# A change to a kernel

A Trainium2 kernel in raw Bass. Each change is traced through the code before it is run; then its result is given, and at the end why.

## The inputs

From the reference program:

~~~python
D_MODEL = 1024
BATCH = 1
SEQ = 512
DEPTH = 1
MIX_WIDTH = D_MODEL
GMLP_WIDTH = MIX_WIDTH // 2
RWKV_WIDTH = MIX_WIDTH - GMLP_WIDTH
HEAD_DIM = 64
GMLP_HEADS = GMLP_WIDTH // HEAD_DIM
RWKV_HEADS = RWKV_WIDTH // HEAD_DIM
CHUNK = 128
DECAY_LORA = 32
ICLR_LORA = 32
GATE_LORA = 96
RWKV_PROJ = 3 * RWKV_WIDTH + DECAY_LORA + ICLR_LORA + GATE_LORA
IN_WIDTH = 2 * GMLP_WIDTH + RWKV_PROJ
N_GROUPS = 4
EXPERTS_PER_GROUP = 8
N_EXPERTS = N_GROUPS * EXPERTS_PER_GROUP
TOP_K = 2
EXPERT_HIDDEN = 512
MOE_BLOCK = 128
RMS_EPS = 1e-6
LN_EPS = 1e-5
GN_EPS = 64e-5
DEPTH_2 = 2
PLE_DIM = 256
N_EVEN = (DEPTH_2 + 1) // 2
N_ODD = DEPTH_2 // 2
SSD_HEADS = 16
SSD_HEAD_DIM = 64
SSD_INNER = SSD_HEADS * SSD_HEAD_DIM
SSD_GROUPS = 2
SSD_HPG = SSD_HEADS // SSD_GROUPS
SSD_STATE = 128
SSD_CONV = 4
SSD_CHUNK = 128
SSD_XBC = SSD_INNER + 2 * SSD_GROUPS * SSD_STATE
SC_DIM = 1024
SC_CONV = 3
MIX_IN = SSD_INNER + SSD_XBC + SSD_HEADS + 3 * SC_DIM
MIX_OUT = SSD_INNER + SC_DIM
def setup_inputs(seed=0):
    out = dict(first_inputs(seed))
    for name, value in second_inputs(seed + 1).items():
        if name != "x":
            out[name + "_2"] = value
    return out
def setup_inputs(seed=0):
    import zlib
    import numpy as np
    out = dict(_drawn_inputs(seed))
    spreads = {}
    factors = {'ada_b': 4.974,
     'norm1_g': 3.462,
     'gmlp_ln_w': 7.621,
     'gmlp_ln_b': 29.05,
     'gmlp_bs': 3.46,
     'rwkv_w2': 6.962,
     'rwkv_a0': 2.727,
     'rwkv_k_k': 26.138,
     'rwkv_k_a': 5.449,
     'rwkv_gn_w': 27.071,
     'rwkv_gn_b': 46.335,
     'norm2_g': 3.524,
     'router_group_b': 8.0,
     'router_expert_b': 22.628,
     'ssd_conv_b_2': 8.0,
     'ssd_d_2': 4.399,
     'ssd_norm_w_2': 29.595,
     'b_qkv_2': 8.0,
     'attn_sinks_2': 8.0,
     'b_o_2': 5.052,
     'b_ple_gate_2': 8.0}
    for name, (base, spread) in spreads.items():
        noise = np.random.default_rng([zlib.crc32(name.encode()), seed]).standard_normal(out[name].shape)
        drawn = base * np.exp(spread * noise) if base else spread * noise
        out[name] = jnp.asarray(drawn.astype(out[name].dtype))
    for name, factor in factors.items():
        out[name] = (out[name] * factor).astype(out[name].dtype)
    return out
~~~

## The kernel

This version passes the check below. Parts that the changes do not touch are left out, as marked.

~~~python
from contextlib import ExitStack
import numpy as np
import concourse.bass as bass
from concourse import mybir
ALU = mybir.AluOpType
ACT = mybir.ActivationFunctionType
AX = mybir.AxisListType
F32 = mybir.dt.float32
I32 = mybir.dt.int32
F32R = mybir.dt.float32r
P = 128
SEQ = 512
D = 1024
KT = D // P
NCH = SEQ // P
HD = 64
LEVELS = 7
RAW = 4
RING = 8
UNIT = 2048
N_EXP = 32
# ... lines 22 to 29 left out
FT = FF // P
# ... lines 31 to 98 left out
def dense_plan():
    plan = []
    def unit(group, nk, nc, fill):
# ... lines 102 to 109 left out
    for name, lo in (("zu", 0), ("r", 1024), ("k", 1536), ("v", 2048)):
        for j in range(2):
            mat((name, j), "w_in", 0, cols(lo + 256 * j, lo + 256 * j + 256))
    mat(("lora_wa",), "w_in", 0, cols(2560, 2624))
    mat(("lora_g",), "w_in", 0, cols(2624, 2720))
    for j in range(8, 24):
        mat(("ada", j), "ada_w", 0, cols(256 * j, 256 * j + 256))
# ... lines 117 to 132 left out
    def ffn(layer):
        for half in range(2):
            for j in GATE_TILES[half]:
                unit(("gu", layer, j), KT, 256, lambda a, j=j: np.concatenate(
                    [rows(a["w_ffn_gate_2"][layer], 0, 8, cols(P * j, P * j + P)),
                     rows(a["w_ffn_up_2"][layer], 0, 8, cols(P * j, P * j + P))], 2))
            for j in range(4):
                for k0, nk in HALF_UNITS[half]:
                    mat(("down", layer, half, j), "w_ffn_down_2", layer, cols(256 * j, 256 * j + 256), k0, nk)
# ... lines 142 to 150 left out
    for j in range(4):
        unit(("wo", j), KT, 256, lambda a, j=j: rows(
# ... lines 153 to 155 left out
PLAN, N_FIRST = dense_plan()
MOE_UNITS = 6 * N_EXP
SPLIT_UNITS = [i for i, p in enumerate(PLAN) if p[0][0] not in ("ada",)]
SPLIT_NO = {i: n for n, i in enumerate(SPLIT_UNITS)}
UNITS_OF = {}
for _i, (_g, _nk, _nc, _) in enumerate(PLAN):
    UNITS_OF.setdefault(_g, []).append((_i, _nk, _nc))
GROUPS = [g for g in dict.fromkeys(p[0] for p in PLAN) if g[0] not in ("ada", "zv")]
# ... lines 164 to 183 stand in the diff
    a += [("comb", m, h) for m in range(4) for h in range(2)] + [("ss", 3)]
    a += [("da_t",), ("last",)]
    a += [("bct", c) for c in range(4)] + [("xst", c, h) for c in range(4) for h in range(2)]
    a += [("cb", g) for g in range(2)]
    a += [("stt", c, g) for c in range(3) for g in range(2)]
    a += [("acs", 0), ("acs", 1)]
# ... lines 190 to 201 left out
AUX = aux_plan()
AUX_NO = {name: i for i, name in enumerate(AUX)}
assert len(AUX_NO) == len(AUX)
# ... lines 205 to 213 left out
PART_NO = {name: i for i, name in enumerate(act_split_plan())}
# ... lines 215 to 223 left out
        self.eng, self.sem, self.n = eng, sem, 0
# ... lines 225 to 228 left out
def last_unit(group):
    return UNITS_OF[group][-1][0]
def build(nc, x_t, params, w_dense, p_t, moe_gate, moe_up, moe_down, out_t, stop=None):
    ctx = ExitStack()
    with ctx:
        at_byte = [SBUF_AT]
        def sb(name, cols_):
            at = at_byte[0]
            at_byte[0] += -(-cols_ * 4 // 32) * 32
            return nc.alloc_sbuf_tensor_at(name, [P, cols_], F32, offset=at)
        sem = Named(nc, ctx)
# ... lines 240 to 244 left out
        mod = sb("mod", 48)
# ... lines 246 to 250 left out
        psA = ctx.enter_context(nc.psum_tensor("psA", [P, 4, 512], F32))
        ident, ones, blk = (masks[:, P * i:P * i + P] for i in range(3))
        strict_u = masks[:, 3 * P:4 * P]
        pair = masks[:, 3 * P:5 * P].rearrange("p (a t) -> p a t", a=2)
        level = [masks[:, (5 + i) * P:(6 + i) * P] for i in range(LEVELS)]
        def pc(name, j=None, n=1):
            lo, w = PCOL[name]
            return par[:, lo:lo + w] if j is None else par[:, lo + j:lo + j + n]
        def flat(lo, n):
            return arena[:, lo:lo + n]
# ... lines 261 to 266 left out
        RF, KF, VF, KKF, AF, CF, EF = (flat(o + 2048 * i, 2048) for i in range(7))
        LO = area(o + 14336, 3)
        sp = o + 14336 + 1536
        BTK, KTK, VTK, UU, SAS = (flat(sp + 512 * i, 512) for i in range(5))
        ST, T2 = flat(sp + 2560, 512), flat(sp + 3072, 512)
        VTOK = area(sp + 2816, 4)
        T1 = area(sp + 1536, 1)
        small = flat(sp + 4864, 512)
        AR = HF.rearrange("p (j c a t) -> p j c a t", j=4, c=4, a=2)
        def ring_of(u, nk, nco):
            lo = (u % RAW) * UNIT
            return ring[:, lo:lo + nk * nco].rearrange("p (k n) -> p k n", k=nk)
        def bank(name):
            return psA[:, AUX_NO[name] % 4, :]
        def dbank(group):
            return psD[:, GROUP_NO[group] % 2, :, :]
        def ready(eng, name):
            eng.wait_ge(sem("aux_ready"), AUX_NO[name] + 1)
        def freed(name):
            return sem(f"aux_free{AUX_NO[name] % 4}")
        def group_ready(eng, group):
            eng.wait_ge(sem("units_done"), last_unit(("zv",) if group[0] == "zv" else group) + 1)
        def group_freed(group):
            return sem(f"pair_free{GROUP_NO[group] % 2}")
        def loaded(eng, u):
            eng.wait_ge(sem(f"ring_full{u % RAW}"), 16 * (u // RAW + 1))
        def parts_of(u, nk, nco):
            lo = 2 * (SPLIT_NO[u] % 2) * UNIT
            return [ring_r[:, lo + UNIT * i:lo + UNIT * i + nk * nco].rearrange("p (k n) -> p k n", k=nk)
                    for i in range(2)]
        def area_r(lo, tiles):
            if (lo, tiles) not in rounded:
                rounded[lo, tiles] = nc.alloc_sbuf_tensor_at(f"rounded{lo}_{tiles}", [P, tiles * SEQ], F32R,
                                                             offset=arena_at + 4 * lo)
            return rounded[lo, tiles][:, :].rearrange("p (k t) -> p k t", k=tiles)
        def parts(hi, lo, tiles):
            return area_r(hi, tiles), area_r(lo, tiles)
# ... lines 304 to 313 left out
                self(last_unit(("zv",) if group[0] == "zv" else group) + 2)
        def part_ready(eng, name, k):
            eng.wait_ge(sem("x_lo"), PART_NO[(name, k)] + 1)
        def part_hi_ready(eng, name, k):
            eng.wait_ge(sem("x_hi"), PART_NO[(name, k)] + 1)
        g1_at, g2_at = ((RAW + 2 * (SPLIT_NO[last_unit((g,))] % 2)) * UNIT for g in ("lora_g", "lora_wa"))
# ... lines 320 to 326 stand in the diff
        AB = RF.rearrange("p (h a t) -> p h a t", h=8, a=2)
        AK = KKF.rearrange("p (h a t) -> p h a t", h=8, a=2)
        BLOCKS = N_EXP + MAX_OVER
        X0_P = parts(14336, 27648, 8)
        row_token = nc.dram_tensor("row_token", (BLOCKS * CAP, 1), F32, kind="Internal").ap()
        token_rows = nc.dram_tensor("token_rows", (SEQ, D), F32, kind="Internal").ap()
# ... lines 333 to 339 left out
        HT = flat(MB, 4096).rearrange("p (m d) -> p m d", m=4)
        msmall = flat(MB + 4096, 2560)
        at = [0]
        def take_small(n, *shape):
            lo = at[0]
            at[0] += n
            v = msmall[:, lo:lo + n]
# ... lines 347 to 362 left out
        XG = [flat(MB + 6656 + 1024 * i, 1024) for i in range(2)]
        XO = flat(MB + 8704, 1024)
        SG, HB, HO = (flat(MB + 10752 + 512 * i, 512) for i in range(3))
# ... lines 366 to 369 left out
        YS = [flat(MB + 12288 + 1024 * i, 1024) for i in range(2)]
        YG = [flat(MB + 14336 + 1024 * i, 1024) for i in range(4)]
# ... lines 372 to 393 left out
        def moe_sync(sp_):
            sp_.wait_ge(sem("units_done"), N_FIRST)
            with sp_.Fori(0, N_EXP // 4) as i:
                for s in range(4):
                    for j in range(6):
# ... lines 399 to 401 left out
                        dst, src = expert_unit(bass.ds(i * 4 + s, 1), j, slot_tile(v % RAW))
                        sp_.dma_start(dst, src).then_inc(sem(f"m_full{v % RAW}"), 16)
            for j in range(PARTS):
                sp_.wait_ge(sem("m_lo"), MOE_UNITS + j + 1)
                dst, src = expert_unit(slice(N_EXP - 1, N_EXP), j, slot_tile(j % RAW))
                sp_.dma_start(dst, src).then_inc(sem(f"m_full{j % RAW}"), 16)
# ... lines 408 to 411 left out
            with sp_.If(n_over > 0):
                for b in range(MAX_OVER):
                    ex = sp_.value_load(over_i[0:1, b:b + 1], min_val=0, max_val=N_EXP - 1)
                    for j in range(6):
                        dst, src = expert_unit(bass.ds(ex, 1), j, slot_tile(j))
                        sp_.dma_start(dst, src).then_inc(sem("o_weights"), 16)
                    sp_.wait_ge(sem("o_stored"), (b + 1) * 16)
        def moe_pool(pool, step):
# ... lines 420 to 446 left out
            for e in range(2, N_EXP + 2):
                buf = e % 2
                pool.wait_ge(sem("xt_ready"), e - 1)
                pool.indirect_dma_start(XG[buf], None, token_rows,
                                        bass.IndirectOffsetOnAxis(ap=idx[:, e:e + 1], axis=0))\
                    .then_inc(sem(f"xg_in{buf}"), 16)
# ... lines 453 to 472 left out
        def moe_act(act, step, root, ahead, x_hi):
# ... lines 474 to 480 left out
            for b in range(2):
                act.dma_start(spare[b:b + 1, :], ident[0:1, :]).then_inc(sem(f"y_stored{b}"), 16)
# ... lines 483 to 486 left out
            for m in range(4):
                for h in range(2):
                    n_ = ("ht", m, h)
                    ready(act, n_)
                    act.activation(HT[:, m, 512 * h:512 * h + 512], bank(n_), ACT.Copy).then_inc(freed(n_), 1)
                    act.wait_ge(freed(n_), AUX_NO[n_] // 4 + 1)
                act.dma_start(token_rows[P * m:P * m + P, :], HT[:, m, :]).then_inc(sem("rows_out"), 16)
            def x_copy(count, buf):
                act.wait_ge(sem("xt_ready"), count)
                act.activation(XEP[buf][0], x_banks, ACT.Copy).then_inc(sem("xe_hi"), 1)
            def m_cut(i, v):
                act.wait_ge(sem(f"m_full{v % RAW}"), (i * 6 + (v // RAW + 1)) * 16)
                act.wait_ge(sem("m_used"), i * 24 + (v + 1))
                act.activation(expert_parts(v)[0], slot_tile(v % RAW), ACT.Copy).then_inc(sem("m_hi"), 1)
            act.wait_ge(sem("idx_ready"), 1)
            act.wait_ge(sem("units_done"), N_FIRST)
# ... lines 503 to 507 left out
            with act.Fori(0, N_EXP // 4) as i:
                for s in range(4):
# ... lines 510 to 518 left out
                    act.activation(HTP[0][:, 0, :], h_bank, ACT.Copy).then_inc(sem("ht_hi"), 1)
# ... lines 520 to 523 left out
                    act.activation(YS[s % 2], y_banks, ACT.Copy).then_inc(sem("y_copied"), 1)
# ... lines 525 to 532 left out
            with act.If(n_over > 0):
                with act.Fori(0, MAX_OVER) as b:
                    act.wait_ge(sem("o_xt"), b + 1)
                    act.activation(XO, x_banks, ACT.Copy).then_inc(sem("o_xe"), 1)
# ... lines 537 to 539 left out
                    act.activation(YS[0], y_banks, ACT.Copy).then_inc(sem("o_ys"), 1)
# ... lines 541 to 553 left out
        def moe_vector(dve, step, take, inv_sqrt, ahead, x_lo):
# ... lines 555 to 558 left out
            take(("ss", 2), dve.tensor_scalar(small[:, :], bank(("ss", 2)), 1.0 / D, 1e-6, ALU.mult, ALU.add))
# ... lines 560 to 629 left out
            dve.tensor_copy(idx, bank(ix)[:, 0:BLOCKS]).then_inc(freed(ix), 1)
            dve.wait_ge(freed(ix), AUX_NO[ix] // 4 + 1)
# ... lines 632 to 636 left out
            def x_rest(count, buf):
                dve.wait_ge(sem("xe_hi"), count)
                dve.tensor_tensor(XEP[buf][1], x_banks, XEP[buf][0], ALU.subtract).then_inc(sem("xe_lo"), 1)
# ... lines 640 to 687 left out
            take(("ss", 3), dve.tensor_scalar(small[:, :], bank(("ss", 3)), 1.0 / D, 1e-6, ALU.mult, ALU.add))
# ... lines 689 to 698 left out
        def moe_tensor(pe, aux, filled, dense, colsum, product):
# ... lines 700 to 752 left out
            for n in range(4):
                pe.wait_ge(sem(f"aux_free{n}"), (AUX_NO[("idx",)] - n) // 4 + 1)
# ... lines 755 to 873 left out
        def second_act(act, step, root, ahead, x_hi):
            for j in range(8):
# ... lines 876 to 880 left out
                act.activation(GB[j % 2], dbank(g)[:, 0, :], ACT.Copy).then_inc(sem("sc_c"), 1)
                ahead.leave(g)
            for q in range(12):
# ... lines 884 to 887 left out
                dst = YS2[:, q, :] if q < 8 else BC[:, q - 8, :]
                act.activation(dst, dbank(g)[:, b, :], ACT.Identity, scale=pc("conv_w", 36 + q),
                               bias=pc("conv_b", q)).then_inc(sem("conv_a"), 1)
                act.wait_ge(sem("conv_b"), q + 1)
                act.activation(dst, dst, ACT.Silu).then_inc(sem("xbc_done"), 1)
# ... lines 893 to 897 left out
            act.activation(gain[0:16, 56:57], pc("a_log")[0:16], ACT.Exp).then_inc(sem("a_exp"), 1)
            for c in range(4):
                n_ = ("bct", c)
                ready(act, n_)
                act.activation(BTOK[:, c].rearrange("p g n -> p (g n)"), bank(n_)[:, 0:256], ACT.Copy)\
                   .then_inc(freed(n_), 1)
# ... lines 904 to 906 left out
            for h in range(16):
# ... lines 908 to 912 left out
                act.activation(CE[h % 4], bank(n_), ACT.Exp).then_inc(freed(n_), 1)
# ... lines 914 to 952 left out
            for layer in range(2):
                if layer == 1:
                    ahead.leave(("vv",))
                    for i in range(N_ATT + 4):
# ... lines 957 to 965 left out
                        if 2 <= i < N_ATT + 2:
# ... lines 967 to 972 left out
                            act.activation(PTB[k % 2][:, 0:2 * w], bank(n_)[:, 0:2 * w], ACT.Copy)\
                               .then_inc(freed(n_), 1)
                        if 3 <= i < N_ATT + 3:
# ... lines 976 to 979 left out
                            act.activation(OA[:, j, P * n:P * n + P], bank(n_)[:, 0:P], ACT.Copy)\
                               .then_inc(freed(n_), 1)
                    n_ = ("pv", N_ATT - 1)
                    act.wait_ge(freed(n_), AUX_NO[n_] // 4 + 1)
# ... lines 984 to 1036 left out
        def second_vector(dve, step, take, inv_sqrt, ahead, x_lo):
# ... lines 1038 to 1063 left out
            for q in range(12):
                g, b = ("xbc", q // 2), q % 2
                dst = YS2[:, q, :] if q < 8 else BC[:, q - 8, :]
# ... lines 1067 to 1100 left out
            last = acs.rearrange("h (c t) -> h c t", c=4)[:, :, P - 1]
# ... lines 1102 to 1155 left out
            for h in range(16):
# ... lines 1157 to 1166 left out
                dve.wait_ge(freed(n_), AUX_NO[n_] // 4 + 1)
# ... lines 1168 to 1201 left out
            def layer_norm(n):
# ... lines 1203 to 1209 left out
                dve.nop().then_inc(freed(m_), 1)
# ... lines 1211 to 1349 left out
        def second_tensor(pe, aux, filled, dense, colsum, weights, product, tile_of):
# ... lines 1351 to 1384 left out
            for c in range(4):
                n_ = ("bct", c)
                pe.wait_ge(freed(n_), AUX_NO[n_] // 4 + 1)
# ... lines 1388 to 1397 left out
            for j in range(8):
# ... lines 1399 to 1404 left out
                for o_ in range(2):
                    h = 2 * j + o_
                    for c in range(4):
                        cs = slice(P * c, P * c + P)
                        dst = out[HD * o_:HD * o_ + HD, cs]
# ... lines 1410 to 1419 left out
            for j in range(4):
                dense(("mix_out", j), lambda k: (YS_HI[k], YS_LO[:, k, :]),
                      at="ys" if j == 0 else None, order=lambda k: (k + 8) % 16)
# ... lines 1423 to 1435 left out
            for layer in range(2):
                if layer == 1:
# ... lines 1438 to 1443 left out
                    u, nk, nco = UNITS_OF[g][0]
# ... lines 1445 to 1450 left out
                    mm.then_inc(sem("units_done"), 1)
                    pe.wait_ge(sem("qkv"), 1)
                    for i in range(N_ATT + 3):
# ... lines 1454 to 1467 left out
                        if i >= 3:
# ... lines 1469 to 1473 left out
                            pe.wait_ge(freed(n_), AUX_NO[n_] // 4 + 1)
# ... lines 1475 to 1483 left out
                    pe.wait_ge(freed(n_), AUX_NO[n_] // 4 + 1)
# ... lines 1485 to 1487 left out
                for half in range(2):
                    for j in GATE_TILES[half]:
                        dense(("gu", layer, j), xr, at=("gu", layer) if j == 0 else None)
                    for j in range(4):
                        dense(("down", layer, half, j),
                              lambda k: (HID_P[0][:, k % HS, :], HID_P[1][:, k % HS, :]),
                              at=("hid", layer) if j == 0 else None, order=lambda k, half=half: FT // 2 * half + k)
# ... lines 1495 to 1505 left out
        def _(sp_):
            sp_.dma_start(XF, x_t).then_inc(sem("x_in"), 16)
            sp_.dma_start(par[:, :], params).then_inc(sem("par_in"), 16)
            def load(i):
                _, nk, nco, _ = PLAN[i]
                if i >= RAW:
                    if i - RAW in SPLIT_NO:
                        sp_.wait_ge(sem("w_lo"), SPLIT_NO[i - RAW] + 1)
                    else:
                        sp_.wait_ge(sem("units_done"), i - RAW + 1)
                lo = (i % RAW) * UNIT
                sp_.dma_start(ring[:, lo:lo + nk * nco], w_dense[i, :, 0:nk * nco])\
                   .then_inc(sem(f"ring_full{i % RAW}"), 16)
            for i in range(N_FIRST):
                load(i)
                if PLAN[i][0] == ("lora_g",):
                    for n, g in ((1, "lora_wa"), (0, "lora_g")):
                        at = g1_at if n == 0 else g2_at
                        sp_.wait_ge(sem("units_done"), last_unit((g,)) + 1)
                        sp_.dma_start(ring[:, at:at + UNIT], w_dense[len(PLAN) + n]).then_inc(sem(f"gm{n + 1}_in"), 16)
# ... lines 1526 to 1535 left out
        def _(pool):
# ... lines 1537 to 1543 left out
            step(pool.affine_select(out=ident, in_=ident, compare_op=ALU.is_equal, fill=0.0, base=0,
# ... lines 1545 to 1549 left out
            for i, m in enumerate(level):
# ... lines 1551 to 1570 left out
        def _(act):
# ... lines 1572 to 1577 left out
            def cut(n):
                u = SPLIT_UNITS[n]
                _, nk, nco, _ = PLAN[u]
                loaded(act, u)
                if n >= 2:
                    act.wait_ge(sem("units_done"), SPLIT_UNITS[n - 2] + 1)
                act.activation(parts_of(u, nk, nco)[0], ring_of(u, nk, nco), ACT.Copy).then_inc(sem("w_hi"), 1)
            ahead = Ahead(cut)
            ahead.limit = last_unit(("lora_g",))
            def x_hi(dst, src, **kw):
                act.activation(dst, src, ACT.Identity if kw else ACT.Copy, **kw).then_inc(sem("x_hi"), 1)
            act.wait_ge(sem("x_in"), 16)
# ... lines 1590 to 1595 stand in the diff
                act.activation(H[:, k, :], H[:, k, :], ACT.Identity, scale=gain[:, k:k + 1],
                               bias=mod[:, k:k + 1]).then_inc(sem("h1"), 1)
                act.wait_ge(sem("h1"), k + 1)
                x_hi(H_P[0][:, k, :], H[:, k, :])
            for h in range(2):
                ahead.enter(("zv", h))
# ... lines 1602 to 1611 left out
            root(small[:, 48:52])
            act.wait_ge(sem("omm"), 1)
            n = 0
            for name, buf in (("r", R), ("k", K), ("v", V)):
                for h in range(2):
                    ahead.enter((name, h))
                    group_ready(act, (name, h))
                    for b in range(2):
                        j = 2 * h + b
                        act.activation(buf[:, j, :], dbank((name, h))[:, b, :], ACT.Identity,
# ... lines 1622 to 1636 left out
            for j in range(4):
                ready(act, ("wl", j))
                act.activation(C[:, j, :], bank(("wl", j)), ACT.Sigmoid, bias=pc("w0", j))\
                   .then_inc(freed(("wl", j)), 1)
            for j in range(4):
                ready(act, ("al", j))
                act.activation(A[:, j, :], bank(("al", j)), ACT.Sigmoid, bias=pc("a0", j))\
                   .then_inc(freed(("al", j)), 1)
# ... lines 1645 to 1650 left out
            for k_, name in ((0, "exp_r"), (1, "exp_a"), (2, "exp_b")):
# ... lines 1652 to 1655 left out
                elif k_ == 1:
                    act.activation(CF, CF, ACT.Exp).then_inc(sem(name), 1)
                else:
                    act.activation(EF, EF, ACT.Exp, scale=-1.0).then_inc(sem(name), 1)
            for c in range(NCH):
                for nm, buf in (("bt", BTK), ("kt", KTK), ("vt", VTK)):
                    ready(act, (nm, c))
                    if c > 0:
                        ready(act, ("st", c - 1))
                    act.activation(buf, bank((nm, c)), ACT.Copy).then_inc(freed((nm, c)), 1)
                for lv in range(LEVELS):
                    for q in range(2):
# ... lines 1668 to 1673 stand in the diff
                act.activation(SAS, bank(("sa", c)), ACT.Copy).then_inc(freed(("sa", c)), 1)
                ready(act, ("y", c))
                act.activation(V[:, :, P * c:P * c + P],
                               bank(("y", c)).rearrange("p (j t) -> p j t", j=4), ACT.Copy)\
                   .then_inc(freed(("y", c)), 1)
            for j in range(4):
# ... lines 1680 to 1697 left out
        def _(dve):
# ... lines 1699 to 1705 left out
            def take(name, ins):
                ins.then_inc(freed(name), 1)
                dve.wait_ge(freed(name), AUX_NO[name] // 4 + 1)
            def cut(n):
                u = SPLIT_UNITS[n]
                _, nk, nco, _ = PLAN[u]
                hi, lo_ = parts_of(u, nk, nco)
                dve.wait_ge(sem("w_hi"), n + 1)
                dve.tensor_tensor(lo_, ring_of(u, nk, nco), hi, ALU.subtract).then_inc(sem("w_lo"), 1)
# ... lines 1715 to 1720 left out
            lo = PCOL["mu_r"][0]
            dve.tensor_scalar(gain[:, 8:23], par[:, lo:lo + 15], -1.0, 1.0, ALU.mult, ALU.add)\
               .then_inc(sem("omm"), 1)
            step(dve.tensor_scalar(gain[:, 24:28], pc("k_a"), -1.0, 1.0, ALU.mult, ALU.add))
            ready(dve, ("ss", 1))
            take(("ss", 1), dve.tensor_scalar(small[:, :], bank(("ss", 1)), 1.0 / D, 1e-6, ALU.mult, ALU.add))
            inv_sqrt(dve.nop(), small[:, :])
            ready(dve, ("mod",))
            take(("mod",), dve.tensor_tensor(mod[:, 0:16], bank(("mod",))[:, 0:16], pc("ada_b", 0, 16), ALU.add))
            step(dve.scalar_tensor_tensor(gain[:, 0:8], mod[:, 8:16], 1.0, pc("norm1_g"), ALU.add, ALU.mult))
            for k in range(KT):
                dve.tensor_tensor(H[:, k, :], X[:, k, :], small[:, :], ALU.mult).then_inc(sem("xn1"), 1)
# ... lines 1733 to 1749 left out
            for name, buf in (("r", R), ("k", K), ("v", V)):
                for h in range(2):
                    ahead.enter((name, h))
                    for b in range(2):
                        j = 2 * h + b
                        dve.wait_ge(sem("shift_a"), n + 1)
                        ins = dve.scalar_tensor_tensor(
# ... lines 1757 to 1784 left out
            for j in range(4):
                dve.wait_ge(freed(("al", j)), AUX_NO[("al", j)] // 4 + 1)
# ... lines 1787 to 1800 left out
            for j in range(4):
                ready(dve, ("bon", j))
                take(("bon", j), dve.tensor_tensor(YC[:, 4 + j, :], bank(("bon", j)), V[:, j, :], ALU.mult))
            step(dve.tensor_scalar(CF, CF, -float(np.exp(-0.5)), None, ALU.mult))
# ... lines 1805 to 1807 left out
            half = small[:, 64:80]
# ... lines 1809 to 1814 left out
            step(dve.tensor_tensor(cum, cum, half.unsqueeze(2).to_broadcast([P, 16, P]), ALU.subtract))
            dve.nop().then_inc(sem("cum"), 1)
            step(dve.tensor_tensor(CF, EF, CF, ALU.subtract))
# ... lines 1818 to 1837 left out
            for c in range(4):
# ... lines 1839 to 1842 left out
                take(n_, dve.tensor_tensor(t1, bank(n_).rearrange("p (j t) -> p j t", j=4), bs, ALU.add))
                step(dve.tensor_tensor(YC[:, 0:4, P * c:P * c + P], YC[:, 0:4, P * c:P * c + P], t1, ALU.mult))
            dve.nop().then_inc(sem("ya"), 1)
            for c in range(NCH):
                for q in range(4):
                    for nm, buf in (("ab", AB), ("ak", AK)):
                        pass
                for nm, buf in (("ab", AB), ("ak", AK)):
                    for q in range(4):
                        n_ = (nm, c, q)
                        ready(dve, n_)
                        if c > 0:
                            ready(dve, ("y", c - 1))
                        take(n_, dve.tensor_tensor(
# ... lines 1857 to 1897 stand in the diff
                    fac = gain[:, 32:48].rearrange("p (j c) -> p j c", c=4)[:, :, c:c + 1]\
                        .to_broadcast([P, 4, P])
                    stv = ST.rearrange("p (j v) -> p j v", j=4)
                    t1v = T2[:, :].rearrange("p (j v) -> p j v", j=4)
                    psv = bank(n_).rearrange("p (j v) -> p j v", j=4)
                    blkb = blk.unsqueeze(1).to_broadcast([P, 4, P])
                    dve.wait_ge(sem("chunk_gain"), 1)
                    take(n_, dve.tensor_tensor(t1v, psv, blkb, ALU.mult))
# ... lines 1906 to 1909 left out
            for c in range(NCH):
                dve.wait_ge(freed(("y", c)), AUX_NO[("y", c)] // 4 + 1)
            for j in range(4):
                n_ = ("gnm", j)
                ready(dve, n_)
                take(n_, dve.scalar_tensor_tensor(E[:, j, :], bank(n_), -1.0 / HD, V[:, j, :], ALU.mult, ALU.add))
                dve.nop().then_inc(sem("gn_c"), 1)
            for j in range(4):
                n_ = ("gnv", j)
                ready(dve, n_)
                take(n_, dve.tensor_scalar(T1[:, 0, :], bank(n_), 1.0 / HD, 64e-5, ALU.mult, ALU.add))
                inv_sqrt(dve.nop(), T1[:, 0, :])
                step(dve.tensor_tensor(E[:, j, :], E[:, j, :], T1[:, 0, :], ALU.mult))
                step(dve.tensor_scalar(E[:, j, :], E[:, j, :], pc("gn_w", j), pc("gn_b", j), ALU.mult, ALU.add))
                step(dve.tensor_tensor(YC[:, 4 + j, :], YC[:, 4 + j, :], E[:, j, :], ALU.add))
            for j in range(4):
                n_ = ("gg", j)
                ready(dve, n_)
                take(n_, dve.tensor_tensor(YC[:, 4 + j, :], YC[:, 4 + j, :], bank(n_), ALU.mult))
# ... lines 1929 to 1933 left out
            for h in range(4):
                ahead.enter(("w_out", h))
                group_ready(dve, ("w_out", h))
                for b in range(2):
                    j = 2 * h + b
                    step(dve.scalar_tensor_tensor(X[:, j, :], dbank(("w_out", h))[:, b, :], mod[:, 16 + j:17 + j],
# ... lines 1940 to 1944 left out
            moe_vector(dve, step, take, inv_sqrt, ahead, x_lo)
            if stop == 2:
                return
            second_vector(dve, step, take, inv_sqrt, ahead, x_lo)
        @block.tensor
        def _(pe):
            done_aux = [0]
            def aux(name):
                n = done_aux[0]
                assert AUX[n] == name, (AUX[n], name)
                done_aux[0] += 1
                if n >= 4:
                    pe.wait_ge(sem(f"aux_free{n % 4}"), n // 4)
                return psA[:, n % 4, :]
            def filled(mm):
                mm.then_inc(sem("aux_ready"), 1)
            def weights(u, nk, nco):
                pe.wait_ge(sem("w_lo"), SPLIT_NO[u] + 1)
                return parts_of(u, nk, nco)
            def product(out, w, x, start, stop_):
                for i, (a, b) in enumerate(((1, 0), (0, 1), (0, 0))):
                    mm = pe.matmul(out, w[a], x[b], start=start and i == 0, stop=stop_ and i == 2)
                return mm
            def dense(group, rhs, widths=(P, P), at=None, order=lambda k: k):
# ... lines 1969 to 1971 left out
                units = UNITS_OF[group]
                k0, total = 0, sum(nk for _, nk, _ in units)
                for u, nk, nco in units:
                    w = weights(u, nk, nco)
                    off = 0
                    for b, width in enumerate(widths):
                        for k in range(nk):
                            if b == 0 and at is not None:
                                part_ready(pe, at, order(k0 + k))
# ... lines 1981 to 1983 left out
                    mm.then_inc(sem("units_done"), 1)
                    k0 += nk
            def tile_of(both):
                return lambda k: (both[0][:, k, :], both[1][:, k, :])
            def colsum(name, src, tiles, m=ones):
                out = aux(name)
# ... lines 1990 to 2012 stand in the diff
                    for k in range(nk):
                        kk_ = 4 * i + k
                        if m == 0:
                            part_ready(pe, "h1", kk_)
                        mm = product(psD[:, m // 2, m % 2, :], [v[:, kk_, P * m:P * m + P] for v in H_P],
                                     [v[:, k, :] for v in w], kk_ == 0, kk_ == KT - 1)
                mm.then_inc(sem("units_done"), 1)
# ... lines 2020 to 2047 left out
            for c in range(NCH):
                tk = slice(P * c, P * c + P)
                for nm, src in (("bt", A), ("kt", K), ("vt", V)):
                    out = aux((nm, c))
                    for j in range(4):
                        mm = pe.transpose(out[:, P * j:P * j + P], src[:, j, tk], ident)
                    filled(mm)
                pe.wait_ge(sem("ar"), 8)
                for nm, src in (("ab", A), ("ak", K)):
                    for q in range(4):
                        out = aux((nm, c, q))
                        hp = slice(HD * (q % 2), HD * (q % 2) + HD)
                        for i in range(2):
                            j = 2 * (q // 2) + i
# ... lines 2062 to 2070 stand in the diff
                    pe.wait_ge(sem("lm"), LEVELS * c + lv + 1)
                    for q in range(2):
                        out = aux(("u", c, lv, q))
# ... lines 2074 to 2101 stand in the diff
                out = aux(("u0", c))
                for h in range(8):
                    j = h // 2
                    if c > 0 and h % 2 == 0:
                        pe.matmul(out[:, P * j:P * j + P], AR[:, j, c, 0, :], ST[:, P * j:P * j + P],
                                  start=True, stop=False, skip_group_check=True)
# ... lines 2108 to 2111 left out
                pe.wait_ge(freed(("u0", c)), AUX_NO[("u0", c)] // 4 + 1)
                for h in range(8):
                    mm = pe.matmul(out[:, HD * h:HD * h + HD], hs(XT, h), UU[:, HD * h:HD * h + HD],
# ... lines 2115 to 2117 left out
                pe.wait_ge(freed(("sa", c)), AUX_NO[("sa", c)] // 4 + 1)
                for h in range(8):
                    j, hp = h // 2, slice(HD * (h % 2), HD * (h % 2) + HD)
# ... lines 2121 to 2123 left out
                    pe.matmul(o_, SAS[:, HD * h:HD * h + HD], AB[:, h, 1, :], start=(c == 0), stop=False)
                    mm = pe.matmul(o_, VTK[:, HD * h:HD * h + HD], AK[:, h, 1, :], start=False, stop=True)
                filled(mm)
                if c < NCH - 1:
                    out = aux(("st", c))
                    for j in range(4):
                        ts_ = slice(P * j, P * j + P)
# ... lines 2131 to 2133 left out
            for c in range(NCH):
                pe.wait_ge(freed(("y", c)), AUX_NO[("y", c)] // 4 + 1)
# ... lines 2136 to 2144 left out
            for h in range(4):
                dense(("w_out", h), tile_of(YC_P), at="yc" if h == 0 else None)
# ... lines 2147 to 2159 left out
    for i, (_, nk, nco, fill) in enumerate(PLAN):
# ... lines 2161 to 2178 left out
~~~

## The check

Each version is built for the chip and then run in the instruction-level simulator with its race detector on. The run must end, and the outputs must be finite and agree with the reference within bounds. A version can fail by a data race, a semaphore race, a deadlock, NaN or inf, wrong values, a read of memory that it has not written, or a refusal by the build. The simulator fills memory that was never written with NaN and refuses most reads of bytes that still belong to an earlier tile. The race detector takes semaphore waits and drains, with what follows from them, as order. Queue order serves between TensorE's matmuls and transposes, except in the row-tile case below; on another engine it does not order a compute instruction's write after an earlier compute instruction's read, whatever the distance. It also counts as data races, when nothing orders them, two engines on one PSUM bank and 32-partition quadrant, reads included; two matmuls from different row tiles of one tiling mode into one bank and quadrant; and two Pool instructions in which different Q7 cores both read or both write the same 16 partitions, the cores being counted from each operand's start partition. A wait on an engine's compute instruction covers its earlier compute instructions. Most reads of SBUF or PSUM bytes last written under another tensor's name are refused, padding included.

## Change 1, to the kernel above

~~~diff
--- before.py
+++ after.py
@@ -164,20 +164,24 @@
 GROUPS = [("zv", 0), ("zv", 1)] + GROUPS
 GROUP_NO = {g: i for i, g in enumerate(GROUPS)}
 def aux_plan():
-    a = [("ss", 1), ("mod",)]
+    a = [("ss", 1)] + [("mr", 0, j) for j in range(8)] + [("mod",)]
     a += [("wl", j) for j in range(4)] + [("al", j) for j in range(4)]
     a += [("kn", j) for j in range(4)] + [("bon", j) for j in range(4)]
     a += [("gm", c) for c in range(4)]
     for c in range(NCH):
         a += [("bt", c), ("kt", c), ("vt", c)]
         a += [("ab", c, q) for q in range(4)] + [("ak", c, q) for q in range(4)]
-        a += [("mo", c)]
         for lv in range(LEVELS):
             a += [("u", c, lv, q) for q in range(2)]
+            if 1 <= lv <= 4:
+                a += [("mr", c + 1, lv - 1)]
             if lv > 0:
-                if lv < LEVELS - 1:
-                    a += [("xn", c, lv, q) for q in range(2)]
-                a += [("xt", c, lv, q) for q in range(2)]
+                for q in range(2):
+                    if lv < LEVELS - 1:
+                        a += [("xn", c, lv, q)]
+                    a += [("xt", c, lv, q)]
+                if lv in (2, 4):
+                    a += [("mo", c, lv // 2 - 1)]
         a += [("u0", c), ("sa", c), ("y", c)] + ([("st", c)] if c < NCH - 1 else [])
     a += [("gnm", j) for j in range(4)] + [("gnv", j) for j in range(4)] + [("gg", j) for j in range(4)]
     a += [("ss", 2), ("lg",), ("rank",)] + [("ht", m, h) for m in range(4) for h in range(2)] + [("idx",)]
@@ -320,7 +324,9 @@
         G1, G2 = ring[:, g1_at:g1_at + UNIT], ring[:, g2_at:g2_at + UNIT].rearrange("p (k n) -> p k n", k=4)
         LORAS = [(("lora_wa",), 0, 32, 0), (("lora_wa",), 1, 32, 1), (("lora_g",), 0, 96, 2)]
         VTMP = flat(sp + 2816, 2048)
-        LM, UI = CF[:, 0:1024], CF[:, 1024:2048]
+        LM = [CF[:, 0:1024], flat(o + 14336, 1024)]
+        UI = CF[:, 1024:2048]
+        MROW0, MROW = flat(sp, 2048), small
         H_P = parts(o + 3 * 2048, o + 5 * 2048, 8)
         YC_P = parts(o, o + 4 * 2048, 8)
         XI, XT = EF[:, 0:1024], EF[:, 1024:2048]
@@ -1590,6 +1596,13 @@
             act.activation(YF, XF, ACT.Square).then_inc(sem("sq1"), 1)
             act.wait_ge(sem("par_in"), 16)
             root(small[:, :])
+            def mod_row(c, j, at, dst):
+                n_ = ("mr", c, j)
+                ready(act, n_)
+                act.activation(dst[0:1, 256 * at:256 * at + 256], bank(n_)[0:1, 0:256], ACT.Copy)\
+                   .then_inc(freed(n_), 1)
+            for j in range(8):
+                mod_row(0, j, j, MROW0)
             ahead(last_unit(("zv",)))
             for k in range(KT):
                 act.wait_ge(sem("xn1"), k + 1)
@@ -1668,6 +1681,11 @@
                         ready(act, ("u", c, lv, q))
                         act.activation(UI[:, 512 * q:512 * q + 512], bank(("u", c, lv, q)), ACT.Copy)\
                            .then_inc(freed(("u", c, lv, q)), 1)
+                    if 1 <= lv <= 4:
+                        n = lv - 1
+                        if lv == 3:
+                            ready(act, ("mo", c, 0))
+                        mod_row(c + 1, n, n % 2, MROW)
                 ready(act, ("u0", c))
                 act.activation(UU, bank(("u0", c)), ACT.Copy).then_inc(freed(("u0", c)), 1)
                 ready(act, ("sa", c))
@@ -1857,41 +1875,45 @@
                             buf[:, 4 * (q // 2) + q % 2:4 * (q // 2) + q % 2 + 3:2], bank(n_).rearrange("p (h a t) -> p h a t", h=2, a=2),
                             pair.unsqueeze(1).to_broadcast([P, 2, 2, P]), ALU.mult))
                 idb = ident.unsqueeze(1).to_broadcast([P, 8, P])
-                lmv, xiv, xtv = (t.rearrange("p (h t) -> p h t", h=8) for t in (LM, XI, XT))
+                xiv, xtv = (t.rearrange("p (h t) -> p h t", h=8) for t in (XI, XT))
+                lmv = [t.rearrange("p (h t) -> p h t", h=8) for t in LM]
+                def level_part(lv):
+                    if lv >= 2:
+                        ready(dve, ("u", c, lv - 2, 1))
+                    dve.tensor_tensor(lmv[lv % 2], AB[:, :, 0, :], level[lv].unsqueeze(1).to_broadcast([P, 8, P]),
+                                      ALU.mult).then_inc(sem("lm"), 1)
+                level_part(0)
+                level_part(1)
                 for lv in range(LEVELS):
-                    if lv == 1:
-                        n_ = ("mo", c)
-                        ready(dve, n_)
-                        lo = 16 + 8 * c
-                        take(n_, dve.tensor_tensor(mod[:, lo:lo + 8], bank(n_)[:, 0:8], pc("ada_b", lo, 8), ALU.add))
-                    if lv > 0:
-                        ready(dve, ("u", c, lv - 1, 1))
-                    step(dve.tensor_tensor(lmv, AB[:, :, 0, :], level[lv].unsqueeze(1).to_broadcast([P, 8, P]),
-                                           ALU.mult))
-                    dve.nop().then_inc(sem("lm"), 1)
                     if lv == 0:
-                        step(dve.tensor_tensor(xtv, lmv, idb, ALU.add))
+                        dve.wait_ge(sem("lm"), LEVELS * c + 1)
+                        step(dve.tensor_tensor(xtv, lmv[0], idb, ALU.add))
                         for q in range(2):
                             n_ = ("u", c, lv, q)
                             ready(dve, n_)
                             dve.wait_ge(freed(n_), AUX_NO[n_] // 4 + 1)
                             qs = slice(4 * q, 4 * q + 4)
-                            step(dve.tensor_tensor(xiv[:, qs], UI.rearrange("p (h t) -> p h t", h=8)[:, qs],
-                                                   idb[:, qs], ALU.add))
-                            dve.nop().then_inc(sem("x_new"), 1)
+                            dve.tensor_tensor(xiv[:, qs], UI.rearrange("p (h t) -> p h t", h=8)[:, qs],
+                                              idb[:, qs], ALU.add).then_inc(sem("x_new"), 1)
                         continue
-                    if lv < LEVELS - 1:
-                        for q in range(2):
-                            n_ = ("xn", c, lv, q)
+                    if lv + 1 < LEVELS:
+                        level_part(lv + 1)
+                    for q in range(2):
+                        qs = slice(512 * q, 512 * q + 512)
+                        for nm, buf in (("xn", XI), ("xt", XT))[lv == LEVELS - 1:]:
+                            n_ = (nm, c, lv, q)
                             ready(dve, n_)
-                            take(n_, dve.tensor_tensor(XI[:, 512 * q:512 * q + 512], XI[:, 512 * q:512 * q + 512],
-                                                       bank(n_), ALU.add))
-                    for q in range(2):
-                        n_ = ("xt", c, lv, q)
+                            if nm == "xn" or lv == LEVELS - 1:
+                                dve.wait_ge(sem("x_new"), 2 * (LEVELS * c + lv - 1) + q + 1)
+                            dve.tensor_tensor(buf[:, qs], buf[:, qs], bank(n_), ALU.add).then_inc(freed(n_), 1)
+                        dve.wait_ge(freed(n_), AUX_NO[n_] // 4 + 1)
+                        dve.nop().then_inc(sem("x_new"), 1)
+                    if lv in (2, 4):
+                        n_ = ("mo", c, lv // 2 - 1)
                         ready(dve, n_)
-                        take(n_, dve.tensor_tensor(XT[:, 512 * q:512 * q + 512], XT[:, 512 * q:512 * q + 512],
-                                                   bank(n_), ALU.add))
-                        dve.nop().then_inc(sem("x_new"), 1)
+                        lo = 16 + 8 * c + 4 * (lv // 2 - 1)
+                        dve.tensor_tensor(mod[:, lo:lo + 4], bank(n_)[:, 0:4], pc("ada_b", lo, 4), ALU.add)\
+                           .then_inc(freed(n_), 1)
                 if c < NCH - 1:
                     n_ = ("st", c)
                     ready(dve, n_)
@@ -1990,23 +2012,29 @@
                 for k in range(tiles):
                     mm = pe.matmul(out, m, src(k), start=(k == 0), stop=(k == tiles - 1))
                 filled(mm)
-            def modulation(out, units):
-                for n, j in enumerate(units):
-                    u, nk, nco = UNITS_OF[("ada", j)][0]
-                    loaded(pe, u)
-                    w = ring_of(u, nk, nco)
-                    for b in range(2):
-                        for k in range(KT):
-                            mm = pe.matmul(out[:, 2 * n + b:2 * n + b + 1], w[:, k, P * b:P * b + P],
-                                           pc("c", k), start=(k == 0), stop=(k == KT - 1))
-                    mm.then_inc(sem("units_done"), 1)
+            def modulation(c, j, unit):
+                out = aux(("mr", c, j))
+                u, nk, nco = UNITS_OF[("ada", unit)][0]
+                loaded(pe, u)
+                w = ring_of(u, nk, nco)
+                for k in range(KT):
+                    mm = pe.matmul(out[0:1, 0:256], pc("c", k), w[:, k, :], start=(k == 0), stop=(k == KT - 1))
+                mm.then_inc(sem("aux_ready"), 1)
+                pe.matmul(out[0:1, 256:257], pc("c", KT - 1), w[:, KT - 1, 255:256], start=True, stop=True)\
+                  .then_inc(sem("units_done"), 1)
+            def to_column(name, row, n, last):
+                out = aux(name)
+                pe.wait_ge(freed(last), AUX_NO[last] // 4 + 1)
+                for i in range(n):
+                    mm = pe.matmul(out[:, i:i + 1], row[0:1, P * i:P * i + P], ones[0:1, 0:1], start=True, stop=True)
+                filled(mm)
             pe.wait_ge(sem("consts"), 1)
             pe.wait_ge(sem("sq1"), 1)
             colsum(("ss", 1), lambda k: YC[:, k, :], KT)
             pe.wait_ge(sem("par_in"), 16)
-            out = aux(("mod",))
-            modulation(out, range(8))
-            pe.matmul(out[:, 16:17], ident, pc("c", 0), start=True, stop=True).then_inc(sem("aux_ready"), 1)
+            for j in range(8):
+                modulation(0, j, j)
+            to_column(("mod",), MROW0, 16, ("mr", 0, 7))
             for i, (u, nk, nco) in enumerate(UNITS_OF[("zv",)]):
                 w = weights(u, nk, nco)
                 for m in range(4):
@@ -2062,9 +2090,6 @@
                             mm = pe.matmul(out[:, 256 * i:256 * i + 256], src[hp, j, tk],
                                            AR[hp, j, c, :, :].rearrange("p a t -> p (a t)"), start=True, stop=True)
                         filled(mm)
-                out = aux(("mo", c))
-                modulation(out, range(8 + 4 * c, 12 + 4 * c))
-                filled(pe.matmul(out[:, 8:9], ident, pc("c", 0), start=True, stop=True))
                 def hs(t, h):
                     return t[:, P * h:P * h + P]
                 for lv in range(LEVELS):
@@ -2074,28 +2099,30 @@
                         if lv > 0:
                             pe.wait_ge(sem("x_new"), 2 * (LEVELS * c + lv - 1) + q + 1)
                         for i in range(4):
-                            mm = pe.matmul(out[:, P * i:P * i + P], hs(LM, 4 * q + i),
+                            mm = pe.matmul(out[:, P * i:P * i + P], hs(LM[lv % 2], 4 * q + i),
                                            ident if lv == 0 else hs(XI, 4 * q + i), start=True, stop=True)
                         filled(mm)
+                    if 1 <= lv <= 4:
+                        modulation(c + 1, lv - 1, 7 + 4 * c + lv)
                     if lv == 0:
                         continue
-                    if lv < LEVELS - 1:
-                        for q in range(2):
-                            n_ = ("u", c, lv, q)
+                    for q in range(2):
+                        n_ = ("u", c, lv, q)
+                        if lv < LEVELS - 1:
                             out = aux(("xn", c, lv, q))
                             pe.wait_ge(freed(n_), AUX_NO[n_] // 4 + 1)
                             for i in range(4):
                                 mm = pe.matmul(out[:, P * i:P * i + P], hs(XT, 4 * q + i), hs(UI, 4 * q + i),
                                                start=True, stop=True)
                             filled(mm)
-                    for q in range(2):
-                        n_ = ("u", c, lv, q)
                         out = aux(("xt", c, lv, q))
                         pe.wait_ge(freed(n_), AUX_NO[n_] // 4 + 1)
                         for i in range(4):
                             mm = pe.matmul(out[:, P * i:P * i + P], hs(UI, 4 * q + i), hs(XT, 4 * q + i),
                                            start=True, stop=True)
                         filled(mm)
+                    if lv in (2, 4):
+                        to_column(("mo", c, lv // 2 - 1), MROW, 4, ("mr", c + 1, lv - 1))
                 pe.wait_ge(sem("x_new"), 2 * LEVELS * (c + 1))
                 if c > 0:
                     pe.wait_ge(sem("state"), c)
~~~

### Trace

1. Hunks in order.
 - `aux_plan`: eight `("mr",0,j)` slots go before `mod`. Each chunk gets four `mr` slots, two `mo` slots in place of one, and `xn`/`xt` interleaved by half.
 - Buffers: `LM` becomes a pair, CF[0:1024] and flat(o+14336,1024). `MROW0`=flat(sp,2048), `MROW`=`small`.
 - ACT: `mod_row` copies 256 values of a PSUM bank's row 0 to SBUF and increments `aux_free`. It is called eight times early, and at lv 1 to 4 of each chunk.
 - Vector: `level_part` runs one level ahead. `lm` and `x_new` increments move, and `mo` adds four columns.
 - PE `modulation`: one bank per ada unit, row form, with increments of `aux_ready` and `units_done`. `to_column` turns the row into columns.
 - PE start: eight `modulation(0,j,j)`, then `to_column(("mod",))`.
 - PE chunk: the old `mo` goes, `LM[lv % 2]` is used, and `modulation`/`to_column` sit inside the level loop.

2. Does PE issue in plan order, given the assert in `aux`? Start: ss=0, mr=1..8, mod=9. Then wl 10-13, al 14-17, kn 18-21, bon 22-25, gm 26-29, bt/kt/vt 30-32, ab 33-36, ak 37-40. Chunk 0, lv 0: u 41,42. lv 1: u 43,44, mr 45, xn 46, xt 47, xn 48, xt 49. lv 2: u 50,51, mr 52, then 53-56, mo 57. lv 6: u 79,80, xt 81,82; then u0 83. PE walks u, u, modulation, (xn, xt) per q, to_column, and `continue` at lv 0 comes after the `1 <= lv <= 4` test, which lv 0 fails. The orders agree.

3. Unit numbers: `7 + 4 * c + lv` gives 8..11 for c=0 and 20..23 for c=3. These are the sixteen later ada units, and j=0..7 cover the first eight. The same units are consumed once each.

4. Operands. `pe.matmul(out[0:1, 0:256], pc("c", k), w[:, k, :], ...)`: stationary [128,1], moving [128,256], output one partition and 1 KiB, inside a bank. `to_column`: stationary `row[0:1, 128]`, moving `ones[0:1, 0:1]`, K=1, output [128,1]. Both contract over matching partitions and write fp32 to PSUM, as the Trainium skill's PSUM page wants. Nothing illegal here.

5. What follows the ready signal in `modulation`? The lines are:
 `mm.then_inc(sem("aux_ready"), 1)`
 `pe.matmul(out[0:1, 256:257], pc("c", KT - 1), w[:, KT - 1, 255:256], start=True, stop=True).then_inc(sem("units_done"), 1)`
 For mr(0,0), number 1, bank 1: eight matmuls fill columns 0..255 and the eighth raises `aux_ready` to 2. A ninth matmul then writes column 256 of row 0 in that same bank 1, quadrant 0, and raises only `units_done`.

6. Can ACT already be in that bank? `mod_row(0,0,...)` does `ready(act, n_)`, which is `aux_ready >= 2`, then `act.activation(dst[0:1, ...], bank(n_)[0:1, 0:256], ACT.Copy)`. That wait covers the eighth matmul and its predecessors, not the ninth. No wait on `units_done` stands between the `ready` and the copy. The ninth matmul has no wait either, so it is not behind the copy. Earlier ACT waits are `sq1`-era and `par_in`; `root(small)` rests on ss 1, number 0.

7. Could different columns save it? No. The Trainium skill's PSUM page says TensorE writing and ScalarE reading one bank and 32-partition quadrant collide even on disjoint columns. The check also counts exactly that pair as a data race. The removed code differed: its `units_done` matmuls came first and the extra one (`out[:, 16:17]`, likewise `out[:, 8:9]`) carried `aux_ready`, so it was the last write before the reader. The swap exposes the last write. It recurs for all 24 `mr` banks.

8. Remaining reuse of bank 1: number 5 waits `aux_free1 >= 1`, raised by ACT's copy. The ninth matmul precedes this on PE, so slot reuse adds no separate fault.

9. MROW0 region: sp = o+15872, to o+17920. H_P spans o+6144 to o+14336, so no overlap there. Its writer is `mod_row`, and `to_column` waits `freed(("mr",0,7))`, 8//4+1=3 on bank 0; ACT in-order completions behind that wait cover the earlier rows. Some early scratch lines are left out, so the rest of that region cannot be checked.

10. MROW in chunks: n%2 gives places 0,1,0,1. The lv 1 and 2 rows are read by mo(c,0). At lv 3 ACT does `ready(act, ("mo", c, 0))` before overwriting. At the next chunk, the lv 1 copy waits `mr(c+2,0)`, a later PE number than mo(c,1). Order is present.

11. LM halves: flat(o+14336,1024) lies over LO tiles 0 and 1. LORAS places the 96-wide gate at tile 2, starting o+15360, past LM's end, and wl/al have consumed tiles 0 and 1 earlier. `level_part(2)` waits u(c,0,1) before rewriting LM[0], and level 3 waits u(c,1,1). At the next chunk, Vector has seen xt(c,6,1), after every LM reader.

12. Do the removed Vector waits matter? xn at lv 1, q=0 waits `x_new >= 14c+1`, which covers the XI and XT writes at lv 0. At lv 2 it waits 14c+3, raised after the wait on xt's freed. The xt add itself follows the xn add's wait in the same half. At lv 6, with no xn, the `lv == LEVELS - 1` arm waits. PE's `u` waits `x_new` to the same formula, and XI, XT writes each follow a `ready` that covers the matmul that read them. `lm` totals 7 per chunk. ACT waiting mo(c,0)=57 needs bank 1 from 53, freed by Vector alone, so no cycle appears.

13. Weighing. The level-loop rework is ordered in the printed lines. The fault is in `modulation`: its closing matmul writes the bank after `aux_ready` has released ACT's copy. The missing order exists on every schedule and is first met at mr(0,0), near the start of the kernel, before any value is compared. The column written is not read, so values alone would not expose it. The forecast is a data race by PSUM bank conflict.

Verdict before the run: it fails with a data race (chance of passing: 4 in 100).

### Result

The version failed with a data race.

~~~text
PsumBankConflict: PSUM bank conflict (core 0): Activation READ(psA) and the earlier PE WRITE(psA) both use PSUM bank 5, partitions 0-31, and nothing orders them: the earlier instruction is PE instruction #17 and engine Activation is only synchronized with PE instructions through #16.
Prior Instruction I-7043 :  PE Matmult out=[dt.float32@psA_set+768:[[2048, 1], [1, 1]]] in=[dt.float32@ring_49_set+2047:[[16384, 128], [1, 1]], dt.float32@par_51_set+7:[[919, 128], [1, 1]]] start_tensor_calc=True stop_tensor_calc=True tile_size=(128, 32) tile_position=(0, 0)  update:S[units_done]++1
Current Instruction I-1145 : ACT Activation wait:S[aux_ready]>=2 out=[dt.float32@arena_56_set+28160:[[33600, 1], [1, 256]]] in=[dt.float32@psA_set+512:[[2048, 1], [1, 256]], 0, 1, 0] func=ActivationFunctionType.Copy  update:S[aux_free1]++1
~~~

## Trying a fix

Steps 5 to 7 found it. PE #17 is the ninth matmul of mr(0,0), column 256 at psA+768, updating units_done. ACT's copy reads psA+512 after aux_ready>=2, which covers PE only through #16. The bank's last write must carry aux_ready, without reading the ring slot that units_done releases.

~~~diff
--- before.py
+++ after.py
@@ -2020,7 +2020,6 @@
                 for k in range(KT):
                     mm = pe.matmul(out[0:1, 0:256], pc("c", k), w[:, k, :], start=(k == 0), stop=(k == KT - 1))
-                mm.then_inc(sem("aux_ready"), 1)
-                pe.matmul(out[0:1, 256:257], pc("c", KT - 1), w[:, KT - 1, 255:256], start=True, stop=True)\
-                  .then_inc(sem("units_done"), 1)
+                mm.then_inc(sem("units_done"), 1)
+                filled(pe.matmul(out[0:1, 256:257], pc("c", 0), ones[:, 0:1], start=True, stop=True))
             def to_column(name, row, n, last):
                 out = aux(name)
~~~

The closing matmul now raises aux_ready, so ACT's copy is ordered after every write of the bank, for all 24 mr banks. The eighth matmul, the last reader of the ring slot, raises units_done; the closing one reads only par and masks, so the reload stays safe. Both counts per unit are unchanged. The remaining risk is a second fault in the reworked level loop or the MROW0 and LM overlays, where left-out lines limit the trace. Chance of passing: 81 in 100.

The patched version passed the check.

The run confirms that the patched version passes the check; it was not run on a chip. The patch cures the fault and gives up no part of the change: the copy now also waits for the closing matmul, which is the order that was missing. `to_column` already signals on its last matmul, so no other printed place needs mending. "The bank's last write must carry aux_ready" is too strong: a wait of ACT on `units_done` before the copy would order the pair too.

## Why change 1 failed

The rule is the check's and goes by bank and quadrant, not by bytes. Before the change the closing matmul carried `aux_ready`, so the reader's wait covered every write.

A chip is exposed too. By the Trainium skill's PSUM page, such an overlap raises `PSUM_COLLISION` even on disjoint columns, and the read mostly returns wrong data. Whether the short ninth matmul really overlaps the copy in time is not run.

The trace in hindsight. The forecast of the trace was right, by the real cause. Steps 5 to 7 decided it.

Recounted: aux numbers 1 to 8 for the first rows, 57 for `("mo", 0, 0)`, 83 for `("u0", 0)`, and 8 + 16 = 24 `mr` banks.

Step 9 left part of the `MROW0` region open because of left-out lines. The patched version keeps `MROW0`, `MROW`, the `LM` pair and the reworked waits of steps 9 to 12, so its pass settles those doubts for the check.

To carry over. When two completion signals on a group of matmuls are swapped or moved, check that the waits of a reader on another engine still cover the last matmul that writes that bank and quadrant before the read, even if its column is never read.
